# A change to a kernel

A Trainium2 kernel in Tile for eight cores. Each change is traced through the code before it is run; then its result is given, and at the end why.

## The inputs

From the reference program:

~~~python
D_MODEL = 1024
BATCH = 1
SEQ = 512
DEPTH = 1
GRID_W = 64
MIX_WIDTH = D_MODEL
NA_HEADS = 8
NA_WIDTH = MIX_WIDTH // 2
NA_HEAD_DIM = NA_WIDTH // NA_HEADS
NA_WIN_ROWS = 8
NA_WIN_COLS = 16
HG_HEADS = 4
HG_WIDTH = MIX_WIDTH // 4
HG_VAL_DIM = HG_WIDTH // HG_HEADS
HG_KEY_DIM = 64
HG_KWIDTH = HG_HEADS * HG_KEY_DIM
HG_CHUNK = 64
MEM_TOKENS = 256
MEM_HEADS = 4
MEM_WIDTH = MIX_WIDTH // 4
MEM_HEAD_DIM = MEM_WIDTH // MEM_HEADS
IN_SPLITS = (NA_WIDTH, NA_WIDTH, NA_WIDTH,
             HG_KWIDTH, HG_KWIDTH, HG_KWIDTH,
             HG_WIDTH, HG_WIDTH,
             MEM_WIDTH)
IN_WIDTH = sum(IN_SPLITS)
PEER_HEADS = 8
PEER_NKEYS = 128
PEER_TOPK = 16
PEER_QDIM = 256
N_EXPERTS = PEER_NKEYS * PEER_NKEYS
PEER_BLOCK = 128
RMS_EPS = 1e-6
kernel_name = 'hybrid_natten_hgrn2_memxattn_peer_encoder'
_drawn_inputs = setup_float32
def setup_float32(seed: int = 0) -> dict:
    key = jax.random.key(0)
    ks = jax.random.split(key, 16)
    nrm = lambda k, shape, scale: jax.random.normal(k, shape, jnp.float32) * scale
    return {
        'x': nrm(ks[0], (BATCH, SEQ, D_MODEL), 1.0),
        'mem': nrm(ks[1], (BATCH, MEM_TOKENS, D_MODEL), 1.0),
        'attn_norm_g': 1.0 + nrm(ks[2], (DEPTH, D_MODEL), 0.02),
        'w_in': nrm(ks[3], (DEPTH, D_MODEL, IN_WIDTH), D_MODEL ** -0.5),
        'na_rpb': nrm(ks[4], (DEPTH, NA_HEADS, 2 * NA_WIN_ROWS - 1, 2 * NA_WIN_COLS - 1), 0.1),
        'hg_lower_bound': nrm(ks[5], (2, DEPTH + 1, HG_KWIDTH), 0.1),
        'hg_out_norm_g': 1.0 + nrm(ks[6], (DEPTH, HG_WIDTH), 0.02),
        'mem_norm_g': 1.0 + nrm(ks[7], (DEPTH, D_MODEL), 0.02),
        'w_mem_kv': nrm(ks[8], (DEPTH, D_MODEL, 2 * MEM_WIDTH), D_MODEL ** -0.5),
        'w_out': nrm(ks[9], (DEPTH, MIX_WIDTH, D_MODEL), MIX_WIDTH ** -0.5),
        'ffn_norm_g': 1.0 + nrm(ks[10], (DEPTH, D_MODEL), 0.02),
        'peer_w_query': nrm(ks[11], (DEPTH, D_MODEL, PEER_HEADS * PEER_QDIM), D_MODEL ** -0.5),
        'peer_sub_keys': nrm(ks[12], (DEPTH, PEER_HEADS, 2, PEER_NKEYS, PEER_QDIM // 2), (PEER_QDIM // 2) ** -0.5),
        'peer_u': nrm(ks[13], (DEPTH, N_EXPERTS, D_MODEL), D_MODEL ** -0.5),
        'peer_v': nrm(ks[14], (DEPTH, N_EXPERTS, D_MODEL), 0.5),
        'final_norm_g': 1.0 + nrm(ks[15], (D_MODEL,), 0.02),
    }
def setup_float32(seed=0):
    import zlib
    import numpy as np
    out = dict(_drawn_inputs(seed))
    spreads = {}
    factors = {'hg_out_norm_g': 13.135,
     'mem_norm_g': 5.814,
     'final_norm_g': 8.187,
     'na_rpb': 6.743,
     'ffn_norm_g': 3.519}
    for name, (base, spread) in spreads.items():
        noise = np.random.default_rng([zlib.crc32(name.encode()), seed]).standard_normal(out[name].shape)
        drawn = base * np.exp(spread * noise) if base else spread * noise
        out[name] = __import__('jax').numpy.asarray(drawn.astype(out[name].dtype))
    for name, factor in factors.items():
        out[name] = (out[name] * factor).astype(out[name].dtype)
    return out
def setup_inputs():
    return {k: jnp.asarray(v).astype(jnp.bfloat16) for k, v in setup_float32(0).items()}
~~~

## The kernel

This version passes the check below. Parts that the changes do not touch are left out, as marked.

~~~python
import heapq
import ml_dtypes
import numpy as np
import concourse.bass as bass
from concourse import mybir
BF = mybir.dt.bfloat16
F32 = mybir.dt.float32
I32 = mybir.dt.int32
U32 = mybir.dt.uint32
U16 = mybir.dt.uint16
ALU = mybir.AluOpType
ACT = mybir.ActivationFunctionType
AX = mybir.AxisListType
GROUPS = [list(range(8))]
EPS = 1e-6
# ... lines 16 to 22 left out
C_FLIP, C_NAM, C_CAUS, C_IOTA, C_SEL, C_KEY, C_CODE, C_END = 0, 128, 192, 448, 576, 640, 896, 996
# ... lines 24 to 26 left out
def _cand_codes():
    code = []
    for a0, na, nb in CAND_ROWS:
        for a in range(a0, a0 + na):
            for b in range(nb):
                code.append(a * 16 + b)
    return np.array(code, dtype=np.int32)
def _table():
    eye = np.eye(128, dtype=np.float32)
# ... lines 36 to 38 left out
    namask = np.tile(np.where(inwin, 0.0, -30000.0)[::-1], (2, 1))
    flip = np.kron(np.eye(2), np.eye(64)[::-1])
# ... lines 41 to 44 left out
    code = np.tile(_cand_codes(), (128, 1))
    words = lambda a: np.ascontiguousarray(a).view(ml_dtypes.bfloat16)
    table = np.zeros((8, 128, C_END), dtype=ml_dtypes.bfloat16)
    for c in range(8):
        parts = [_bf(flip), _bf(namask), words(causal), _bf(iota),
                 _bf(eye[:, (c % 2) * 64:(c % 2) * 64 + 64]), words(key), words(code)]
        table[c] = np.concatenate(parts, axis=1)
    return table
def _merge(*chains):
    heap = [(t, n, c) for n, (t, c) in enumerate(chains)]
    heapq.heapify(heap)
    while heap:
        t, n, c = heapq.heappop(heap)
        dt = next(c, None)
        if dt is not None:
            heapq.heappush(heap, (t + dt, n, c))
def kernel(tc, ins, outs):
    nc = tc.nc
    out = outs[0]
# ... lines 64 to 72 stand in the diff
    both = [np.concatenate([eye_f, 0 * eye_f], axis=1), np.concatenate([0 * eye_f, eye_f[::-1]], axis=1)]
    perm_d = nc.inline_tensor(_bf(np.stack([both[c % 2] for c in range(8)])), name="c_perm")
    eye_d = nc.inline_tensor(_bf(np.eye(128)), name="c_eye")
    rpb_d = nc.dram_tensor("rpb_pad", [1, 640], BF)
    x, mem, w_in = ins["x"][0], ins["mem"][0], ins["w_in"][0]
    w_kv, w_out, w_q = ins["w_mem_kv"][0], ins["w_out"][0], ins["peer_w_query"][0]
    u_sh, v_sh = ins["peer_u"][0], ins["peer_v"][0]
    def sync_after(inst, earlier, why):
        tc.add_manual_dep(inst.ins, earlier.ins.name,
                          mybir.DependencyInfo(mybir.DependencyClass.Sync, mybir.DependencyReason.DATA), reason=why)
    A2A = "R P S F -> S P R F"
    AG = "R P F -> S P R F"
    with tc.sbuf_pool(name="const", bufs=1) as cp, \
         tc.sbuf_pool(name="big", bufs=1) as bp, \
         tc.psum_pool(name="ps", bufs=8) as pp:
# ... lines 88 to 102 stand in the diff
        tab = cp.tile([128, C_END], BF, name="tab")
        eyet = cp.tile([128, 128], BF, name="eyet")
        eye = eyet[:]
        permt = cp.tile([128, 2, 128], BF, name="permt")
        perm = permt[:]
        flip = tab[:, C_FLIP:C_FLIP + 128]
        namask = tab[:, C_NAM:C_NAM + 64]
        causal = tab[:, C_CAUS:C_CAUS + 256].bitcast(I32)
        iota = tab[:, C_IOTA:C_IOTA + 128]
        sel = tab[:, C_SEL:C_SEL + 64]
        key = tab[:, C_KEY:C_KEY + 256].bitcast(I32)
        code = tab[:, C_CODE:C_CODE + 2 * NCAND].bitcast(I32)
# ... lines 115 to 117 left out
        wo = bp.tile([128, 8, 1024], BF, name="wo")
        wq = bp.tile([128, 8, 256], BF, name="wq")
        sk = bp.tile([128, 2, 128], BF, name="sk")
        xo = bp.tile([64, 1024], BF, name="xo")
# ... lines 122 to 129 stand in the diff
            for _ in range(n):
                if utq[0] >= 32:
                    return
                e, hf = utq[0] // 2, utq[0] % 2
                utq[0] += 1
                pt = bank([128, 4, 128], BF)
                for kk_ in range(4):
                    k = hf * 4 + kk_
                    T.transpose(out=pt[:, kk_, :], in_=us[:, e, k * 128:(k + 1) * 128], identity=eye)
                (V.tensor_copy if hf and both else S.copy)(out=uT[:, hf * 4:hf * 4 + 4, e * 128:(e + 1) * 128], in_=pt[:])
# ... lines 140 to 189 stand in the diff
            wcols(448, 2816 + hh * 64)
            big = []
            def throttled(dst, src, depth=3):
                d_ = SP.dma_start(out=dst, in_=src)
                if len(big) >= depth:
                    sync_after(d_, big[-depth], "few loads in flight beside the exchanges")
                big.append(d_)
            SP.dma_start(out=xo[:], in_=x[bass.ds(pid * 64, 64), :])
            for hf in range(2):
                for q in range(2):
                    throttled(wo[hf * 64:hf * 64 + 64, q * 4:q * 4 + 4, :],
                              w_out[hf * 512 + q * 256:hf * 512 + q * 256 + 256, :].rearrange("(r p) d -> p r d", p=64))
            SP.dma_start(out=sk[:], in_=ins["peer_sub_keys"][0][bass.ds(pid, 1), :, :, :].rearrange("o c n q -> (o n) c q"))
            throttled(us[:, 0:1, :], u_sh[0:128, :].rearrange("(e p) d -> p e d", p=128))
            throttled(us[:, 1:2, :], u_sh[128:256, :].rearrange("(e p) d -> p e d", p=128))
            throttled(wq[:], w_q[:, bass.ds(pid * 256, 256)].rearrange("(k p) c -> p k c", p=128))
            for e in range(2, 16):
                throttled(us[:, e:e + 1, :], u_sh[e * 128:e * 128 + 128, :].rearrange("(e p) d -> p e d", p=128))
            junk = cp.tile([128, 1024], BF, name="junk")
# ... lines 209 to 247 stand in the diff
                pzv = bank([128, 4, 64])
                for i in range(4):
                    for k in range(8):
                        T.matmul(pzv[:, i, :], lhsT=hT[:, k, i * 128:(i + 1) * 128], rhs=wz[:, k, 0:64], start=(k == 0), stop=(k == 7))
                yield 1.4
# ... lines 253 to 262 stand in the diff
                    hf, bl = j // 2, j % 2
                    for e, b in enumerate((j, 3 - j)):
# ... lines 265 to 291 stand in the diff
                lf = wp.tile([128, 256], F32, name="lf")
# ... lines 293 to 299 stand in the diff
                bb3 = bb[:].rearrange("p (c t) -> p c t", t=32)
                yield 0.7
                dl = wp.tile([128, 8, 32], F32, name="dl")
                V.tensor_tensor(out=dl[:], in0=bb3[:, :, 31:32].to_broadcast([128, 8, 32]), in1=bb3, op=ALU.subtract)
                dec = wp.tile([128, 16], F32, name="dec")
                for vh in range(2):
                    for hf in range(2):
                        S.activation(out=dec[vh * 64:vh * 64 + 64, hf * 8:hf * 8 + 8], in_=bb3[hf * 64:hf * 64 + 64, :, 31], func=ACT.Exp)
# ... lines 308 to 337 stand in the diff
                        for vh in range(2):
                            T.matmul(pu[vh * 64:vh * 64 + 64, :, j * 4 + q], lhsT=kn[:, q, j, :], rhs=vn[:, j, vh * 32:vh * 32 + 32],
                                     start=True, stop=True, skip_group_check=True)
                S.activation(out=ek[:], in_=dd[:], func=ACT.Exp, scale=-1.0)
                S.activation(out=eq[:], in_=dd[:], func=ACT.Exp)
                yield 0.7
                kt = wp.tile([128, 256], BF, name="kt")
                V.tensor_tensor(out=kt[:], in0=kk[:], in1=ek[:], op=ALU.mult)
                for vh in range(2):
                    for hf in range(2):
                        S.activation(out=eb[vh * 64:vh * 64 + 64, hf * 256:hf * 256 + 256], in_=bb[hf * 64:hf * 64 + 64, :], func=ACT.Exp)
                yield 0.4
                sst = wp.tile([128, 32, 16], BF, name="sst")
                V.tensor_tensor_scan(out=sst[:].rearrange("p v c -> p (v c)"), data0=decx[:].rearrange("p v c -> p (v c)"),
                                     data1=pu[:].rearrange("p v c -> p (v c)"), initial=0.0, op0=ALU.mult, op1=ALU.add)
                qt = wp.tile([128, 256], BF, name="qt")
                pq2 = pqd[:].rearrange("p a b -> p (a b)")
                for hf in range(2):
                    rows = slice(hf * 64, hf * 64 + 64)
                    V.tensor_tensor(out=qt[rows, :], in0=pq2[rows, hf * 256:hf * 256 + 256], in1=eq[rows, :], op=ALU.mult)
                q2 = wp.tile([128, 512], BF, name="q2")
                V.tensor_tensor(out=q2[:], in0=pq2, in1=eb[:], op=ALU.mult)
                yield 1.6
                pas = []
                for hf in range(2):
                    rows = slice(hf * 64, hf * 64 + 64)
                    pa = bank([128, 2, 128])
                    for bl in range(2):
                        cs = slice(bl * 128, bl * 128 + 128)
                        T.matmul(pa[:, bl, :], lhsT=kt[rows, cs], rhs=qt[rows, cs], start=True, stop=True)
                    pas.append(pa)
                yield 0.8
                for hf in range(2):
                    V.copy_predicated(out=atm[:, hf * 2:hf * 2 + 2, :], mask=causal.unsqueeze(1).to_broadcast([128, 2, 128]), data=pas[hf][:])
# ... lines 372 to 374 left out
                for vh in range(2):
                    vsl = slice(vh * 32, vh * 32 + 32)
                    po = bank([128, 4, 32])
                    for j in range(4):
                        T.matmul(po[:, j, :], lhsT=atm[:, j, :], rhs=vn[:, j, vsl], start=(j == 0), stop=False, skip_group_check=True)
                    for j in range(4):
                        for q in range(4):
                            c = j * 4 + q
                            if c:
                                T.matmul(po[q * 32:q * 32 + 32, j, :], lhsT=q2[vh * 64:vh * 64 + 64, c * 32:c * 32 + 32],
                                         rhs=sst[vh * 64:vh * 64 + 64, :, c - 1], start=False, stop=True, skip_group_check=True,
                                         tile_position=(vh * 64, q * 32))
                    (V.tensor_copy if vh else S.copy)(out=osb[:, :, vsl], in_=po[:])
                yield 1.2
                pot = bank([128, 512])
                for j in range(4):
                    for e, b in enumerate((j, 3 - j)):
                        T.matmul(pot[64:128, j * 128:(j + 1) * 128], lhsT=osb[:, b, :], rhs=perm[:, e, :], start=(e == 0), stop=(e == 1),
                                 tile_position=(0, 64))
                pv2 = pot[64:128, :].rearrange("p (s t) -> p s t", s=8)
                S.copy(out=send_hg[64:128, 0:4, 0:64], in_=pv2[:, 0:4])
                V.tensor_copy(out=send_hg[64:128, 4:8, 0:64], in_=pv2[:, 4:8])
                yield 0.5
# ... lines 398 to 411 stand in the diff
                yield 0.8
            def na_tile(i):
                psx = bank([128, 512])
                j0 = 6 - 2 * i
                T.matmul(psx[:], lhsT=flip, rhs=bm2[:, j0 * 64:j0 * 64 + 512], start=True, stop=False)
                T.matmul(psx[:], lhsT=qT[:, i * 128:(i + 1) * 128], rhs=kT[:], start=False, stop=True)
                yield 1.0
                nm = rp.tile([128, 1], F32, name="nm")
                V.tensor_reduce(out=nm[:], in_=psx[:], axis=AX.X, op=ALU.max, negate=True)
                yield 0.75
                pr = rp.tile([128, 512], BF, name="pr")
                sm = rp.tile([128, 1], F32, name="sm")
                S.activation(out=pr[:], in_=psx[:], func=ACT.Exp, bias=nm[:], accum_out=sm[:])
                yield 0.8
                V.reciprocal(out=sm[:], in_=sm[:])
                ptp = bank([128, 4, 128], BF)
                for kb in range(4):
                    T.transpose(out=ptp[:, kb, :], in_=pr[:, kb * 128:(kb + 1) * 128], identity=eye)
                yield 0.6
                PTi = rp.tile([128, 4, 128], BF, name="PTi")
                (V.tensor_copy if i % 2 else S.copy)(out=PTi[:], in_=ptp[:])
                yield 0.6
                pon = bank([128, 64])
                for kb in range(4):
                    T.matmul(pon[:], lhsT=PTi[:, kb, :], rhs=zN[:, kb, 0:64], start=(kb == 0), stop=(kb == 3))
                yield 0.4
                S.activation(out=ona[:, i, :], in_=pon[:], func=ACT.Copy, scale=sm[:])
                yield 0.2
            def na_out():
                pna = bank([64, 512], BF)
                for i in range(4):
                    T.transpose(out=pna[:, i * 128:(i + 1) * 128], in_=ona[:, i, :], identity=eye)
                yield 0.4
                V.tensor_copy(out=send_na[:], in_=pna[:].rearrange("p (s t) -> p s t", s=8))
# ... lines 446 to 462 stand in the diff
                        T.transpose(out=pt[:, k, :], in_=ms[:, i, k * 128:(k + 1) * 128], identity=eye)
# ... lines 464 to 480 stand in the diff
                    rhs = hT[:, k, :].rearrange("p (s t) -> p s t", s=8)[:, :, bass.ds(par * 32, 32)]
                    T.matmul(pzd[:].rearrange("p (s t) -> p s t", s=8), lhsT=wz[:, k, 384:512], rhs=rhs, start=(k == 0), stop=(k == 7))
                yield 1.2
                mqT = wp.tile([64, 256], BF, name="mqT")
                s8 = lambda a: a.rearrange("p (s t) -> p s t", s=8)
                mine = s8(rT[:])[:, :, bass.ds(par * 32, 32)]
                V.scalar_tensor_tensor(out=s8(mqT[:]), in0=s8(pzd[64:128, :]), scalar=0.125, in1=mine[64:128], op0=ALU.mult, op1=ALU.mult)
# ... lines 488 to 494 stand in the diff
                    T.matmul(pms[:, i, :], lhsT=mqT[:, i * 128:(i + 1) * 128], rhs=mkT[:], start=True, stop=True)
                S.activation(out=sg[:], in_=sg[:], func=ACT.Exp, scale=-1.0)
                yield 0.4
                nmm = wp.tile([128, 2], F32, name="nmm")
                V.tensor_reduce(out=nmm[:], in_=pms[:], axis=AX.X, op=ALU.max, negate=True)
                yield 0.2
                S.activation(out=sg[:], in_=sg[:], func=ACT.Ln, bias=1.0)
# ... lines 502 to 504 left out
                for i in range(2):
                    S.activation(out=mp[:, i, :], in_=pms[:, i, :], func=ACT.Exp, bias=nmm[:, i:i + 1], accum_out=smm[:, i:i + 1])
                yield 0.3
                S.activation(out=sg[:], in_=sg[:], func=ACT.Exp, scale=-1.0)
                yield 0.3
                V.reciprocal(out=smm[:], in_=smm[:])
# ... lines 511 to 517 stand in the diff
                    for m in range(2):
                        T.transpose(out=pmt[:, m, i * 128:(i + 1) * 128], in_=mp[:, i, m * 128:(m + 1) * 128], identity=eye)
                yield 0.6
                mPT = wp.tile([128, 2, 256], BF, name="mPT")
                V.tensor_copy(out=mPT[:], in_=pmt[:])
# ... lines 523 to 534 stand in the diff
            skT = bp.tile([128, 2, 128], BF, name="skT")
            V.tensor_copy(out=skT[:], in_=pst[:])
        with tc.manual_schedule(), \
             tc.sbuf_pool(name="workb", bufs=1, reuse_waits="tile") as wp, \
             tc.sbuf_pool(name="rotb", bufs=2, reuse_waits="tile") as rp:
            px = bank([128, 8, 64])
            for dt in range(8):
                T.matmul(px[:, dt, :], lhsT=xo[:, dt * 128:(dt + 1) * 128], rhs=eye[0:64, 0:64], start=(dt == 0), stop=False, skip_group_check=True)
# ... lines 543 to 545 left out
            with tc.collective(replica_groups=GROUPS, shared_outs=[mixT[:], recv_hg[:]], sems=3) as cc:
                i0 = cc.remote_dma_broadcast_einops(mix_me, send_me[64:128], remote_sem=cc.sems[0], rearrange=A2A)
                i1 = cc.remote_dma_broadcast_einops(mixT[0:64], send_na[:], remote_sem=cc.sems[1], rearrange=A2A)
                i2 = cc.remote_dma_broadcast_einops(recv_hg[64:128], send_hg[64:128], remote_sem=cc.sems[2], rearrange=A2A)
# ... lines 550 to 553 left out
            R = slice(64, 128)
# ... lines 555 to 562 left out
            V.tensor_tensor(out=hgo[R], in0=rv[:, :, 0, 0:64], in1=rv[:, :, 1, 0:64], op=ALU.add)
            hsq = wp.tile([128, 256], BF, name="hsq")
            hgof = hgo[R].rearrange("p a b -> p (a b)")
            V.tensor_tensor(out=hsq[R], in0=hgof, in1=hgof, op=ALU.mult)
            phs = bank([128, 256])
            T.matmul(phs[R, :], lhsT=ones[R, 0:64], rhs=hsq[R, :], start=True, stop=True, tile_position=(64, 64))
            px_in((6, 7))
            hrs = wp.tile([128, 256], F32, name="hrs")
            rstd_of(hrs[R, :], phs[R, :], 64, rows=R)
            hg2 = wp.tile([128, 4, 64], F32, name="hg2")
            V.tensor_tensor(out=hg2[R].rearrange("p h (q t) -> p h q t", q=2), in0=rv[:, :, :, 64:96],
                            in1=hgn[R].unsqueeze(2).unsqueeze(3).to_broadcast([64, 4, 2, 32]), op=ALU.mult)
            V.tensor_tensor(out=hgo[R], in0=hgo[R], in1=hg2[R], op=ALU.mult)
            V.tensor_tensor(out=mixT[R, 0:4, :], in0=hgo[R], in1=hrs[R].rearrange("p (h t) -> p h t", h=4), op=ALU.mult)
# ... lines 577 to 579 left out
            S.activation(out=xsq[:], in_=px[:], func=ACT.Square)
            xg = wp.tile([128, 8, 64], F32, name="xg")
            V.tensor_tensor(out=xg[:], in0=px[:], in1=gff.unsqueeze(2).to_broadcast([128, 8, 64]), op=ALU.mult)
            u_transposes(1)
            pss = bank([128, 64])
            for k in range(8):
                T.matmul(pss[:], lhsT=ones[:], rhs=xsq[:, k, :], start=(k == 0), stop=(k == 7))
            r1 = wp.tile([128, 64], F32, name="r1")
            rstd_of(r1[:], pss[:], 1024)
            h2m = wp.tile([128, 8, 64], BF, name="h2m")
            V.tensor_tensor(out=h2m[:], in0=xg[:], in1=r1[:].unsqueeze(1).to_broadcast([128, 8, 64]), op=ALU.mult)
            x1T = wp.tile([128, 8, 64], F32, name="x1T")
            S.copy(out=x1T[:], in_=px[:])
# ... lines 593 to 599 left out
            def dense1(e):
# ... lines 601 to 605 left out
                d_ = SP.dma_start(out=vs[:, e:e + 1, :], in_=v_sh[e * 128:(e + 1) * 128, :].rearrange("(e p) d -> p e d", p=128))
                if e > 1:
                    sync_after(d_, gelus[e - 2], "spread the loads of v")
                gelus.append(g_)
# ... lines 610 to 614 left out
            def routing():
                qph = wp.tile([128, 2, 512], BF, name="qph")
                qpl = wp.tile([128, 2, 512], BF, name="qpl")
                for c in range(2):
# ... lines 619 to 622 left out
                    S.copy(out=qph[:, c, :], in_=pqf)
                    V.tensor_tensor(out=qpl[:, c, :], in0=pqf, in1=qph[:, c, :], op=ALU.subtract)
# ... lines 625 to 627 left out
                for i2 in range(2):
                    psc = bank([128, 4, 128])
                    for ii in range(2):
                        for c in range(2):
                            cs = slice((i2 * 2 + ii) * 128, (i2 * 2 + ii + 1) * 128)
                            T.matmul(psc[:, ii * 2 + c, :], lhsT=qph[:, c, cs], rhs=skT[:, c, :], start=True, stop=False)
                            T.matmul(psc[:, ii * 2 + c, :], lhsT=qpl[:, c, cs], rhs=skT[:, c, :], start=False, stop=True)
                    V.scalar_tensor_tensor(out=scv[:, i2 * 4:i2 * 4 + 4, :].bitcast(I32), in0=psc[:].bitcast(I32), scalar=-128,
                                           in1=key.unsqueeze(1).to_broadcast([128, 4, 128]), op0=ALU.bitwise_and, op1=ALU.bitwise_or)
                def top16(js, src, dst):
                    for j in js:
                        V.max(out=dst(j)[:, 0:8], in_=src(j))
                    for j in js:
                        V.match_replace(out=src(j), in_to_replace=dst(j)[:, 0:8], in_values=src(j), imm_value=POOL_NEG)
                    for j in js:
                        V.max(out=dst(j)[:, 8:16], in_=src(j))
# ... lines 644 to 652 left out
                for a0, na, nb in CAND_ROWS:
                    o = cand[:, :, off:off + na * nb].rearrange("p i (a b) -> p i a b", a=na)
                    V.tensor_tensor(out=o, in0=top[:, :, 0, a0:a0 + na].unsqueeze(3).to_broadcast([128, 4, na, nb]),
                                    in1=top[:, :, 1, 0:nb].unsqueeze(2).to_broadcast([128, 4, na, nb]), op=ALU.add)
                    off += na * nb
                V.scalar_tensor_tensor(out=cand[:].bitcast(I32), in0=cand[:].bitcast(I32), scalar=-256,
                                       in1=code.unsqueeze(1).to_broadcast([128, 4, NCAND]), op0=ALU.bitwise_and, op1=ALU.bitwise_or)
# ... lines 660 to 666 left out
                V.tensor_copy(out=cab[:], in_=ca[:].unsqueeze(3).to_broadcast([128, 2, 64, 2]))
                pick = wp.tile([128, 4, 3, 16], BF, name="pick")
                gx = wp.tile([128, 4, 16], F32, name="gx")
                V.tensor_tensor(out=gx[:], in0=best[:], in1=best[:, :, 0:1].to_broadcast([128, 4, 16]), op=ALU.subtract)
                yield 3.0
                S.activation(out=gx[:], in_=gx[:], func=ACT.Exp)
                gs = wp.tile([128, 4], F32, name="gs")
                ohs = [rp.tile([128, 4, 16, 16], BF, name="oh") for _ in range(2)]
                for c in range(2):
                    V.tensor_tensor(out=ohs[c][:].rearrange("p i k (a d) -> p (i k) a d", d=2), in0=cab[:, c].unsqueeze(2).to_broadcast([128, 64, 8, 2]),
                                    in1=iota[:, 0:16].rearrange("p (a d) -> p a d", d=2).unsqueeze(1).to_broadcast([128, 64, 8, 2]), op=ALU.is_equal)
                for c in range(2):
                    V.tensor_tensor(out=ohs[c][:], in0=ohs[c][:], in1=tkb[:, :, c, :].unsqueeze(2).to_broadcast([128, 4, 16, 16]), op=ALU.mult)
                for c in range(2):
                    with nc.allow_low_precision(reason="one nonzero integer below 128 per sum"):
                        V.tensor_reduce(out=pick[:, :, c, :], in_=ohs[c][:], axis=AX.X, op=ALU.add)
                V.tensor_reduce(out=gs[:], in_=gx[:], axis=AX.X, op=ALU.add)
                V.reciprocal(out=gs[:], in_=gs[:])
                V.tensor_tensor(out=pick[:, :, 2, :], in0=gx[:], in1=gs[:].unsqueeze(2).to_broadcast([128, 4, 16]), op=ALU.mult)
                pick2 = wp.tile([128, 4, 2, 48], BF, name="pick2")
                V.tensor_copy(out=pick2[:], in_=pick[:].rearrange("p i a c -> p i (a c)").unsqueeze(2).to_broadcast([128, 4, 2, 48]))
# ... lines 688 to 699 left out
                pkTr.append(pkT)
                V.tensor_copy(out=pkT[:], in_=ppk[:].unsqueeze(3).to_broadcast([128, 3, 64, 2]))
# ... lines 702 to 704 left out
            def gates(q):
                pkT = pkTr[0]
                ts = slice(q * 16, q * 16 + 16)
                ob = wo[:, q % 2 * 4:q % 2 * 4 + 2, :].rearrange("p a (b c) -> p (a b) c", c=128)
                oa = wo[:, q % 2 * 4 + 2:q % 2 * 4 + 4, :].rearrange("p a (b c) -> p (a b) c", c=128)
                io = iota.rearrange("p (a d) -> p a d", d=2).unsqueeze(1).to_broadcast([128, 16, 64, 2])
                dup = lambda a: pkT[:, a, ts, :].unsqueeze(2).to_broadcast([128, 16, 64, 2])
# ... lines 712 to 715 left out
                V.tensor_tensor(out=oa4, in0=oa4, in1=dup(2), op=ALU.mult)
                yield 3.4
                gsend = rp.tile([128, 8, 16, 16], BF, name="gsend", tag="gs")
                grecv = rp.tile([128, 8, 16, 16], BF, name="grecv", tag="gr")
                for t4 in range(4):
# ... lines 721 to 723 left out
                    S.copy(out=gsend[:].rearrange("p s e t -> p t s e")[:, t4 * 4:t4 * 4 + 4],
# ... lines 725 to 732 left out
            def gate_mult(q, e0, e1):
                ts = slice(q * 16, q * 16 + 16)
                V.tensor_tensor(out=ge[:, e0:e1, :, ts], in0=ge[:, e0:e1, :, ts],
                                in1=grecvs[q][:, :, e0:e1].rearrange("p r e t -> p e r t"), op=ALU.mult)
# ... lines 737 to 743 left out
            _merge((0.0, routing()), (0.1, dense1_chain()), (19.5, gate_chain()))
# ... lines 745 to 804 left out
~~~

## The check

Each version is built for the chip and then run in the instruction-level simulator with its race detector on. The run must end, and the outputs must be finite and agree with the reference within bounds. A version can fail by a data race, a semaphore race, a deadlock, NaN or inf, wrong values, a read of memory that it has not written, or a refusal by the build. The simulator fills memory that was never written with NaN and refuses most reads of bytes that still belong to an earlier tile. Tile gives a tile its slot at its first write; tiles of one tag take their slots in the order in which the code first writes them, while other ready work may be reordered; a deadlock over slots is found when the kernel is built.

## Change 1, to the kernel above

~~~diff
--- before.py
+++ after.py
@@ -64,9 +64,6 @@
     V, S, P, T = nc.vector, nc.scalar, nc.gpsimd, nc.tensor
     SP = nc.sync
     S.preload_act_table_set("natural_log_exp_and_others")
-    pid = nc.partition_id()
-    par = pid % 2
-    hh = pid // 2
     table_d = nc.inline_tensor(_table(), name="c_table")
     zero_d = nc.inline_tensor(_bf(np.zeros((2, 64))), name="c_zero")
     eye_f = np.eye(128, dtype=np.float32)
@@ -88,15 +85,11 @@
         def bank(shape, dt=F32):
             return pp.tile(shape, dt, name="bk", tag="bk")
         epsc = cp.tile([128, 1], F32, name="epsc")
-        V.memset(epsc[:], EPS)
         ones = cp.tile([128, 128], BF, name="ones")
-        V.memset(ones[:], 1.0)
         startm = cp.tile([128, 8, 32], F32, name="startm")
-        V.memset(startm[:], 1.0)
-        V.memset(startm[:, :, 0:1], 0.0)
-        gr = cp.tile([30, 128], BF, name="gr")
-        V.memset(gr[:], 0.0)
+        gr = cp.tile([28, 128], BF, name="gr")
         ga = cp.tile([8, 128], BF, name="ga")
+        glb = cp.tile([2, 128], BF, name="glb")
         def rstd_of(r, ss, n, rows=slice(0, 128)):
             S.activation(out=r, in_=ss, func=ACT.Ln, scale=1.0 / n, bias=epsc[rows, :])
             S.activation(out=r, in_=r, func=ACT.Exp, scale=-0.5)
@@ -122,8 +115,9 @@
         send_na = bp.tile([64, 8, 64], BF, name="send_na")
         send_me = bp.tile([128, 8, 32], BF, name="send_me")
         send_hg = bp.tile([128, 8, 96], BF, name="send_hg")
-        gcol = cp.tile([128, 30], F32, name="gcol")
-        gme, gff, gfin, hgn, lbr = gcol[:, 0:8], gcol[:, 8:16], gcol[:, 16:24], gcol[:, 24:28], gcol[:, 28:30]
+        gcol = cp.tile([128, 28], F32, name="gcol")
+        gme, gff, gfin, hgn = gcol[:, 0:8], gcol[:, 8:16], gcol[:, 16:24], gcol[:, 24:28]
+        lbr = cp.tile([128, 2], F32, name="lbr")
         gat = cp.tile([128, 8], F32, name="gat")
         utq = [0]
         def u_transposes(n=1, both=True):
@@ -140,50 +134,63 @@
         with tc.manual_schedule(), \
              tc.sbuf_pool(name="work", bufs=1) as wp, tc.sbuf_pool(name="rot", bufs=4) as rp:
             hT = wp.tile([128, 8, 512], BF, name="hT")
-            zeros = hT[:, 0, :]
-            V.memset(zeros, 0.0)
             eb = wp.tile([128, 512], F32, name="eb")
-            def warm(n):
-                pw = bank([128, 512])
-                for _ in range(n):
-                    T.matmul(pw[:], lhsT=ones[:], rhs=zeros, start=True, stop=True)
             xs = wp.tile([128, 4, 1024], BF, name="xs")
             wz = wp.tile([128, 8, 512], BF, name="wz")
             ms = wp.tile([128, 2, 1024], BF, name="ms")
             wk = wp.tile([128, 8, 128], BF, name="wk")
             bt = wp.tile([128, 14, 64], BF, name="bt")
+            kn = wp.tile([128, 4, 4, 64], BF, name="kn")
+            atm = wp.tile([128, 4, 128], BF, name="atm")
+            bm = wp.tile([128, 14, 64], BF, name="bm")
+            onesf = wp.tile([128, 128], F32, name="onesf")
+            def rows8(dst, nm):
+                src = ins[nm] if nm == "final_norm_g" else ins[nm][0]
+                P.dma_start(out=dst, in_=src[:].rearrange("(k p) -> k p", p=128) if nm == "final_norm_g" else src.rearrange("(k p) -> k p", p=128))
+            V.memset(ones[:], 1.0)
+            V.memset(epsc[:], EPS)
+            V.memset(gr[:], 0.0)
+            V.memset(startm[:], 1.0)
+            V.memset(startm[:, :, 0:1], 0.0)
+            rows8(ga[:], "attn_norm_g")
+            for i in range(4):
+                SP.dma_start(out=xs[:, i, :], in_=x[i * 128:(i + 1) * 128, :])
+                if i == 0:
+                    SP.dma_start(out=eye, in_=eye_d[:, :])
+            pid = nc.partition_id()
+            par = pid % 2
+            hh = pid // 2
+            def warm(n):
+                pw = bank([128, 128])
+                for _ in range(n):
+                    T.matmul(pw[:], lhsT=ones[:], rhs=ones[:], start=True, stop=True)
             def wcols(col, st):
                 return SP.dma_start(out=wz[:, :, col:col + 64], in_=w_in[:, bass.ds(st, 64)].rearrange("(k p) c -> p k c", p=128))
-            def rows8(dst, nm):
-                src = ins[nm] if nm == "final_norm_g" else ins[nm][0]
-                P.dma_start(out=dst, in_=src.rearrange("(k p) -> k p", p=128) if nm != "final_norm_g" else src[:].rearrange("(k p) -> k p", p=128))
-            SP.dma_start(out=xs[:, 0, :], in_=x[0:128, :])
-            SP.dma_start(out=eye, in_=eye_d[:, :])
-            for i in range(1, 4):
-                SP.dma_start(out=xs[:, i, :], in_=x[i * 128:(i + 1) * 128, :])
             P.dma_start(out=bass.AP(rpb_d[:, :].tensor, 0, [[529, 2], [1, 64]]), in_=zero_d[:, :])
             P.dma_start(out=rpb_d[0:1, 64:529], in_=ins["na_rpb"][0].rearrange("h a b -> h (a b)")[bass.ds(pid, 1), :])
-            rows8(ga[:], "attn_norm_g")
             for hf in range(2):
-                P.dma_start(out=gr[28:30, hf * 64:hf * 64 + 64],
+                P.dma_start(out=glb[:, hf * 64:hf * 64 + 64],
                             in_=ins["hg_lower_bound"][bass.ds(par, 1), :, bass.ds(hh * 64, 64)].rearrange("o l c -> (o l) c"))
             rows8(gr[0:8, :], "mem_norm_g")
-            base = rpb_d[:, :]
-            for rr in range(2):
-                src = bass.AP(base.tensor, 64 + (1 - rr) * 31 - 48, [[1, 64], [31, 14], [1, 64]])
-                P.dma_start(out=bt[rr * 64:(rr + 1) * 64, :, :], in_=src)
             rows8(gr[8:16, :], "ffn_norm_g")
             rows8(gr[16:24, :], "final_norm_g")
             P.dma_start(out=gr[24:28, 64:128], in_=ins["hg_out_norm_g"][0].rearrange("(h v) -> h v", v=64))
+            P.memset(onesf[:], 1.0)
+            P.memset(kn[:], 0.0)
+            P.memset(atm[:], 0.0)
             wcols(64, 1792 + par * 256 + hh * 64)
             SP.dma_start(out=perm, in_=perm_d[bass.ds(pid, 1), :, :].rearrange("o p (e a) -> (o p) e a", e=2))
             wcols(128, 1536 + hh * 64)
             wcols(192, 2304 + hh * 64)
-            SP.dma_start(out=ms[:], in_=mem.rearrange("(m p) d -> p m d", p=128))
             wcols(256, pid * 64)
             wcols(320, 512 + pid * 64)
+            base = rpb_d[:, :]
+            for rr in range(2):
+                src = bass.AP(base.tensor, 64 + (1 - rr) * 31 - 48, [[1, 64], [31, 14], [1, 64]])
+                SP.dma_start(out=bt[rr * 64:(rr + 1) * 64, :, :], in_=src)
+            SP.dma_start(out=tab[:], in_=table_d[bass.ds(pid, 1), :, :].rearrange("o p c -> (o p) c"))
+            SP.dma_start(out=ms[:], in_=mem.rearrange("(m p) d -> p m d", p=128))
             wcols(0, 1024 + pid * 64)
-            SP.dma_start(out=tab[:], in_=table_d[bass.ds(pid, 1), :, :].rearrange("o p c -> (o p) c"))
             SP.dma_start(out=wk[:, :, 0:64], in_=w_kv[:, bass.ds(hh * 64, 64)].rearrange("(k p) c -> p k c", p=128))
             SP.dma_start(out=wk[:, :, 64:128], in_=w_kv[:, bass.ds(256 + hh * 64, 64)].rearrange("(k p) c -> p k c", p=128))
             wcols(384, 2560 + hh * 64)
@@ -209,39 +216,57 @@
             zN = wp.tile([128, 4, 256], BF, name="zN")
             rx = wp.tile([128, 4], F32, name="rx")
             rT = wp.tile([128, 512], F32, name="rT")
-            onesf = wp.tile([128, 128], F32, name="onesf")
             diag = eb[:].rearrange("p (i t) -> p i t", i=4)
-            P.memset(onesf[:], 1.0)
             lbf = cp.tile([128, 3], F32, name="lbf")
-            warm(4)
+            warm(34)
             pga = bank([128, 8], BF)
             T.transpose(out=pga[:], in_=ga[:], identity=eye[0:8, 0:8])
             V.tensor_copy(out=gat[:], in_=pga[:])
+            plb = bank([128, 2], BF)
+            pzf = bank([128, 4, 64])
             for i in range(4):
                 S.activation(out=junk[:], in_=xs[:, i, :], func=ACT.Square, accum_out=rx[:, i:i + 1])
+                if i == 2:
+                    rstd_of(rx[:, 0:3], rx[:, 0:3], 1024)
                 sl = slice(i * 128, i * 128 + 128)
                 pt = bank([128, 8, 128], BF)
                 for k in range(8):
                     T.transpose(out=pt[:, k, :], in_=xs[:, i, k * 128:(k + 1) * 128], identity=eye)
                 V.tensor_tensor(out=hT[:, :, sl], in0=pt[:], in1=gat[:].unsqueeze(2).to_broadcast([128, 8, 128]), op=ALU.mult)
-            rstd_of(rx[:], rx[:], 1024)
-            pzf = bank([128, 4, 64])
+            rstd_of(rx[:, 3:4], rx[:, 3:4], 1024)
+            T.transpose(out=plb[:], in_=glb[:], identity=eye[0:2, 0:2])
+            V.tensor_copy(out=lbr[:], in_=plb[:])
+            V.tensor_tensor(out=lbf[:, 0:1], in0=lbr[:, 1:2], in1=lbr[:, 0:1], op=ALU.subtract)
+            S.activation(out=lbf[:, 1:2], in_=lbf[:, 0:1], func=ACT.Exp)
             for i in range(4):
                 for k in range(8):
                     T.matmul(pzf[:, i, :], lhsT=hT[:, k, i * 128:(i + 1) * 128], rhs=wz[:, k, 64:128], start=(k == 0), stop=(k == 7))
             for i in range(4):
                 V.tensor_scalar(out=zN[:, i, 64:128], in0=pzf[:, i, :], scalar1=rx[:, i:i + 1], scalar2=-80.0, op0=ALU.mult, op1=ALU.max)
+            V.tensor_scalar(out=lbf[:, 1:2], in0=lbf[:, 1:2], scalar1=1.0, scalar2=None, op0=ALU.add)
+            V.reciprocal(out=lbf[:, 0:1], in_=lbf[:, 1:2])
+            V.tensor_scalar(out=lbf[:, 1:2], in0=lbf[:, 0:1], scalar1=-1.0, scalar2=1.0, op0=ALU.mult, op1=ALU.add)
+            V.tensor_scalar(out=lbf[:, 2:3], in0=lbf[:, 1:2], scalar1=-1.0, scalar2=None, op0=ALU.mult)
+            P.tensor_tensor(out=diag, in0=eye.unsqueeze(1).to_broadcast([128, 4, 128]), in1=rx[:].unsqueeze(2).to_broadcast([128, 4, 128]), op=ALU.mult)
+            P.tensor_tensor(out=bm[:], in0=bt[:], in1=namask.unsqueeze(1).to_broadcast([128, 14, 64]), op=ALU.add)
             pzq = bank([128, 4, 128])
-            for i in range(4):
-                for k in range(8):
-                    T.matmul(pzq[:, i, :], lhsT=hT[:, k, i * 128:(i + 1) * 128], rhs=wz[:, k, 128:256], start=(k == 0), stop=(k == 7))
+            def zq():
+                for i in range(4):
+                    for k in range(8):
+                        T.matmul(pzq[:, i, :], lhsT=hT[:, k, i * 128:(i + 1) * 128], rhs=wz[:, k, 128:256], start=(k == 0), stop=(k == 7))
+                yield 1.6
+                V.tensor_tensor(out=zN[:, :, 128:256], in0=pzq[:], in1=rx[:].unsqueeze(2).to_broadcast([128, 4, 128]), op=ALU.mult)
+            def gains():
+                pgc = bank([128, 28], BF)
+                T.transpose(out=pgc[:], in_=gr[:], identity=eye[0:28, 0:28])
+                yield 0.4
+                V.tensor_copy(out=gcol[:], in_=pgc[:])
+                P.tensor_tensor(out=wk[:], in0=wk[:], in1=gme.unsqueeze(2).to_broadcast([128, 8, 128]), op=ALU.mult)
             def row_scales():
-                for i in range(4):
-                    V.tensor_scalar(out=diag[:, i, :], in0=eye, scalar1=rx[:, i:i + 1], scalar2=None, op0=ALU.mult)
                 prt = bank([128, 4, 128])
                 for i in range(4):
                     T.matmul(prt[:, i, :], lhsT=onesf[:], rhs=diag[:, i, :], start=True, stop=True)
-                yield 1.2
+                yield 1.3
                 S.copy(out=rT[:], in_=prt[:].rearrange("p a b -> p (a b)"))
                 yield 0.5
             def na_v():
@@ -253,10 +278,19 @@
                 V.tensor_tensor(out=zN[:, :, 0:64], in0=pzv[:], in1=rx[:].unsqueeze(2).to_broadcast([128, 4, 64]), op=ALU.mult)
                 yield 0.5
             vn = wp.tile([128, 4, 64], BF, name="vn")
-            kn = wp.tile([128, 4, 4, 64], BF, name="kn")
-            atm = wp.tile([128, 4, 128], BF, name="atm")
-            P.memset(kn[:], 0.0)
-            P.memset(atm[:], 0.0)
+            pv_ = bank([128, 4, 64])
+            pqd = bank([128, 4, 128])
+            def hg_qv():
+                for j in range(4):
+                    for e, b in enumerate((j, 3 - j)):
+                        T.matmul(pv_[:, j, :], lhsT=perm[:, e, :], rhs=zN[:, b, 192:256], start=(e == 0), stop=(e == 1))
+                yield 0.4
+                S.copy(out=vn[:], in_=pv_[:])
+                for j in range(4):
+                    for h2_ in range(2):
+                        for e, b in enumerate((j, 3 - j)):
+                            T.matmul(pqd[h2_ * 64:h2_ * 64 + 64, j, :], lhsT=zN[:, b, 128:192], rhs=perm[:, e, :], start=(e == 0), stop=(e == 1))
+                yield 0.5
             def hgrn():
                 pf_ = bank([128, 2, 128])
                 for j in range(4):
@@ -265,27 +299,8 @@
                         T.matmul(pf_[hf * 64:(hf + 1) * 64, bl, :], lhsT=zN[:, b, 64:128], rhs=perm[:, e, :], start=(e == 0), stop=(e == 1))
                 fg = wp.tile([128, 256], F32, name="fg")
                 S.activation(out=fg[:], in_=pf_[:].rearrange("p a b -> p (a b)"), func=ACT.Exp, scale=-1.0)
-                V.tensor_tensor(out=zN[:, :, 128:256], in0=pzq[:], in1=rx[:].unsqueeze(2).to_broadcast([128, 4, 128]), op=ALU.mult)
-                pgc = bank([128, 30], BF)
-                T.transpose(out=pgc[:], in_=gr[:], identity=eye[0:30, 0:30])
-                V.tensor_copy(out=gcol[:], in_=pgc[:])
-                V.tensor_tensor(out=lbf[:, 0:1], in0=lbr[:, 1:2], in1=lbr[:, 0:1], op=ALU.subtract)
-                S.activation(out=lbf[:, 1:2], in_=lbf[:, 0:1], func=ACT.Exp)
-                V.tensor_scalar(out=lbf[:, 1:2], in0=lbf[:, 1:2], scalar1=1.0, scalar2=None, op0=ALU.add)
-                V.reciprocal(out=lbf[:, 0:1], in_=lbf[:, 1:2])
-                V.tensor_scalar(out=lbf[:, 1:2], in0=lbf[:, 0:1], scalar1=-1.0, scalar2=1.0, op0=ALU.mult, op1=ALU.add)
-                V.tensor_scalar(out=lbf[:, 2:3], in0=lbf[:, 1:2], scalar1=-1.0, scalar2=None, op0=ALU.mult)
                 yield 0.4
                 S.activation(out=fg[:], in_=fg[:], func=ACT.Ln, bias=1.0)
-                pv_ = bank([128, 4, 64])
-                for j in range(4):
-                    for e, b in enumerate((j, 3 - j)):
-                        T.matmul(pv_[:, j, :], lhsT=perm[:, e, :], rhs=zN[:, b, 192:256], start=(e == 0), stop=(e == 1))
-                pqd = bank([128, 4, 128])
-                for j in range(4):
-                    for h2_ in range(2):
-                        for e, b in enumerate((j, 3 - j)):
-                            T.matmul(pqd[h2_ * 64:h2_ * 64 + 64, j, :], lhsT=zN[:, b, 128:192], rhs=perm[:, e, :], start=(e == 0), stop=(e == 1))
                 yield 0.45
                 S.activation(out=fg[:], in_=fg[:], func=ACT.Exp, scale=-1.0)
                 yield 0.45
@@ -293,7 +308,6 @@
                 S.activation(out=lf[:], in_=fg[:], func=ACT.Ln, scale=lbf[:, 1:2], bias=lbf[:, 0:1])
                 kk = wp.tile([128, 256], F32, name="kk")
                 V.tensor_scalar(out=kk[:], in0=fg[:], scalar1=lbf[:, 2:3], scalar2=lbf[:, 1:2], op0=ALU.mult, op1=ALU.add)
-                S.copy(out=vn[:], in_=pv_[:])
                 yield 0.6
                 bb = wp.tile([128, 256], F32, name="bb")
                 V.tensor_tensor_scan(out=bb[:], data0=startm[:].rearrange("p c t -> p (c t)"), data1=lf[:], initial=0.0, op0=ALU.mult, op1=ALU.add)
@@ -308,30 +322,25 @@
                 yield 0.4
                 S.activation(out=dl[:], in_=dl[:], func=ACT.Exp)
                 dd = wp.tile([128, 256], F32, name="dd")
-                V.tensor_tensor(out=dd[:].rearrange("p (c t) -> p c t", t=32), in0=bb3, in1=bb3[:, :, 15:16].to_broadcast([128, 8, 32]), op=ALU.subtract)
+                P.tensor_tensor(out=dd[:].rearrange("p (c t) -> p c t", t=32), in0=bb3, in1=bb3[:, :, 15:16].to_broadcast([128, 8, 32]), op=ALU.subtract)
+                P.tensor_scalar(out=dd[:], in0=dd[:], scalar1=-80.0, scalar2=80.0, op0=ALU.max, op1=ALU.min)
                 yield 0.45
                 k2 = wp.tile([128, 256], BF, name="k2")
                 V.tensor_tensor(out=k2[:], in0=kk[:], in1=dl[:].rearrange("p c t -> p (c t)"), op=ALU.mult)
-                V.tensor_scalar(out=dd[:], in0=dd[:], scalar1=-80.0, scalar2=80.0, op0=ALU.max, op1=ALU.min)
                 V.memset(dec[:, 0:1], 0.0)
                 decx = wp.tile([128, 32, 16], F32, name="decx")
                 P.tensor_copy(out=decx[:], in_=dec[:].unsqueeze(1).to_broadcast([128, 32, 16]))
                 yield 0.5
-                pks = []
-                for hf in range(2):
-                    rows = slice(hf * 64, hf * 64 + 64)
-                    pk = bank([128, 2, 64], BF)
-                    for bl in range(2):
-                        T.transpose(out=pk[:, bl, :], in_=k2[rows, bl * 128:bl * 128 + 128], identity=eye[rows, rows])
-                    pks.append(pk)
+                pk = bank([128, 2, 2, 64], BF)
+                for bl in range(2):
+                    T.transpose(out=pk[:, bl].rearrange("p a b -> p (a b)"), in_=k2[:, bl * 128:bl * 128 + 128], identity=eye)
                 eq = wp.tile([128, 256], F32, name="eq")
                 ek = wp.tile([128, 256], F32, name="ek")
                 yield 0.3
                 for q in range(4):
                     qs = slice(q * 32, q * 32 + 32)
-                    S.copy(out=kn[qs, q, 0:2, :], in_=pks[0][qs])
-                    V.tensor_copy(out=kn[qs, q, 2:4, :], in_=pks[1][qs])
-                yield 0.8
+                    (V.tensor_copy if q % 2 else S.copy)(out=kn[qs, q].rearrange("p (hf bl) k -> p bl hf k", hf=2), in_=pk[qs])
+                yield 0.6
                 pu = bank([128, 32, 16])
                 for j in range(4):
                     for q in range(4):
@@ -398,14 +407,11 @@
             qT = wp.tile([64, 512], BF, name="qT")
             kT = wp.tile([64, 512], BF, name="kT")
             ona = wp.tile([128, 4, 64], BF, name="ona")
-            bm = wp.tile([128, 14, 64], BF, name="bm")
             bm2 = bm[:].rearrange("p a b -> p (a b)")
             def na_qk():
                 pqk = bank([128, 512])
                 for k in range(8):
                     T.matmul(pqk[:], lhsT=wz[:, k, 256:384], rhs=hT[:, k, :], start=(k == 0), stop=(k == 7))
-                P.tensor_tensor(out=bm[:], in0=bt[:], in1=namask.unsqueeze(1).to_broadcast([128, 14, 64]), op=ALU.add)
-                P.tensor_tensor(out=wk[:], in0=wk[:], in1=gme.unsqueeze(2).to_broadcast([128, 8, 128]), op=ALU.mult)
                 yield 2.2
                 V.scalar_tensor_tensor(out=qT[:], in0=pqk[0:64, :], scalar=0.125, in1=rT[0:64, :], op0=ALU.mult, op1=ALU.mult)
                 V.tensor_tensor(out=kT[:], in0=pqk[64:128, :], in1=rT[64:128, :], op=ALU.mult)
@@ -446,17 +452,9 @@
                 yield 0.5
             mT = wp.tile([128, 8, 256], BF, name="mT")
             mkT = wp.tile([64, 256], BF, name="mkT")
-            mv = wp.tile([128, 2, 64], BF, name="mv")
+            kv = wp.tile([128, 2, 128], BF, name="kv")
             rm = wp.tile([128, 2], F32, name="rm")
-            def mem_kv():
-                for i in range(2):
-                    S.activation(out=junk[:], in_=ms[:, i, :], func=ACT.Square, accum_out=rm[:, i:i + 1])
-                    yield 1.1
-                rstd_of(rm[:], rm[:], 1024)
-                yield 0.4
-                for i in range(2):
-                    V.tensor_scalar(out=ms[:, i, :], in0=ms[:, i, :], scalar1=rm[:, i:i + 1], scalar2=None, op0=ALU.mult)
-                    yield 0.5
+            def mem_t():
                 for i in range(2):
                     pt = bank([128, 8, 128], BF)
                     for k in range(8):
@@ -464,17 +462,25 @@
                     yield 0.7
                     (V.tensor_copy if i else S.copy)(out=mT[:, :, i * 128:(i + 1) * 128], in_=pt[:])
                     yield 0.5
-                pmk = bank([64, 256])
-                for k in range(8):
-                    T.matmul(pmk[:], lhsT=wk[:, k, 0:64], rhs=mT[:, k, :], start=(k == 0), stop=(k == 7))
-                yield 1.2
-                V.tensor_copy(out=mkT[:], in_=pmk[:])
-                pmv = bank([128, 2, 64])
+            def mem_kv():
+                for i in range(2):
+                    S.activation(out=junk[:], in_=ms[:, i, :], func=ACT.Square, accum_out=rm[:, i:i + 1])
+                    yield 1.1
+                rstd_of(rm[:], rm[:], 1024)
+                yield 0.4
+                pkv = bank([128, 2, 128])
                 for i in range(2):
                     for k in range(8):
-                        T.matmul(pmv[:, i, :], lhsT=mT[:, k, i * 128:(i + 1) * 128], rhs=wk[:, k, 64:128], start=(k == 0), stop=(k == 7))
-                yield 0.8
-                S.copy(out=mv[:], in_=pmv[:])
+                        T.matmul(pkv[:, i, :], lhsT=mT[:, k, i * 128:(i + 1) * 128], rhs=wk[:, k, :], start=(k == 0), stop=(k == 7))
+                yield 1.1
+                for i in range(2):
+                    S.activation(out=kv[:, i, :], in_=pkv[:, i, :], func=ACT.Copy, scale=rm[:, i:i + 1])
+                yield 0.5
+                pmk = bank([64, 256], BF)
+                for i in range(2):
+                    T.transpose(out=pmk[:, i * 128:(i + 1) * 128], in_=kv[:, i, 0:64], identity=eye)
+                yield 0.3
+                V.tensor_copy(out=mkT[:], in_=pmk[:])
                 yield 0.1
                 pzd = bank([128, 256])
                 for k in range(8):
@@ -488,7 +494,7 @@
                 zg = wp.tile([64, 256], F32, name="zg")
                 V.tensor_tensor(out=s8(zg[:]), in0=s8(pzd[0:64, :]), in1=mine[0:64], op=ALU.mult)
                 sg = wp.tile([64, 256], F32, name="sgate")
-                V.tensor_scalar(out=sg[:], in0=zg[:], scalar1=-80.0, scalar2=None, op0=ALU.max)
+                P.tensor_scalar(out=sg[:], in0=zg[:], scalar1=-80.0, scalar2=None, op0=ALU.max)
                 yield 0.6
                 pms = bank([128, 2, 256])
                 for i in range(2):
@@ -511,7 +517,7 @@
                 for i in range(2):
                     V.tensor_scalar(out=mp[:, i, :], in0=mp[:, i, :], scalar1=smm[:, i:i + 1], scalar2=None, op0=ALU.mult)
                 yield 0.5
-                V.tensor_tensor(out=send_hg[64:128, :, 64:96], in0=zg[:].rearrange("p (s t) -> p s t", s=8),
+                P.tensor_tensor(out=send_hg[64:128, :, 64:96], in0=zg[:].rearrange("p (s t) -> p s t", s=8),
                                 in1=sg[:].rearrange("p (s t) -> p s t", s=8), op=ALU.mult)
                 pmt = bank([128, 2, 256], BF)
                 for i in range(2):
@@ -523,12 +529,13 @@
                 yield 0.5
                 pmo = bank([128, 256])
                 for m in range(2):
-                    T.matmul(pmo[64:128, :], lhsT=mv[:, m, :], rhs=mPT[:, m, :], start=(m == 0), stop=(m == 1), tile_position=(0, 64))
+                    T.matmul(pmo[64:128, :], lhsT=kv[:, m, 64:128], rhs=mPT[:, m, :], start=(m == 0), stop=(m == 1), tile_position=(0, 64))
                 yield 0.5
                 V.tensor_copy(out=send_me[64:128], in_=pmo[64:128, :].rearrange("p (s t) -> p s t", s=8))
                 yield 0.4
-            _merge((18.8, hgrn()), (18.9, row_scales()), (21.4, na_qk()), (23.7, na_v()), (24.4, na_tile(0)), (25.3, na_tile(1)),
-                   (26.2, na_tile(2)), (27.1, na_tile(3)), (31.6, na_out()), (21.5, mem_kv()))
+            _merge((16.8, hgrn()), (16.9, zq()), (18.6, row_scales()), (19.0, hg_qv()), (19.8, na_qk()), (20.2, gains()),
+                   (20.5, mem_kv()), (20.0, mem_t()), (23.0, na_tile(0)), (23.4, na_v()),
+                   (23.9, na_tile(1)), (24.8, na_tile(2)), (25.7, na_tile(3)), (31.0, na_out()))
             pst = bank([128, 2, 128], BF)
             for c in range(2):
                 T.transpose(out=pst[:, c, :], in_=sk[:, c, :], identity=eye)
~~~

### Trace

1. Hunks in order.
 - a) `pid`, `par`, `hh` move down. The memsets leave the const block. `gr` and `gcol` shrink from 30 to 28, with new tiles `glb` [2,128] and `lbr` [128,2].
 - b) Load block: `kn`, `atm`, `bm`, `onesf` are created early. `warm` uses `ones`. The two `bt` loads go from the P queue to SP, and `tab` moves.
 - c) Front: 34 warm matmuls, `plb`, rstd split in two, `lbf` arithmetic early, `diag` and `bm` on P. `pzq` is now filled in `zq()`, and `gains()` is new.
 - d) `hg_qv()` takes `pv_`, `pqd`, `vn` out of `hgrn`. `dd` goes to P. One `pk` bank replaces two.
 - e) Memory branch: `mem_t`, and a joint `kv` tile with the scale applied late. `sg` clamp and gate product go to P.
 - f) New `_merge` times.

2. Names. `pid` is now bound after the loads of `xs` and `eye`. The printed code before it (`rows8(ga[:], ...)`, `x[i * 128:...]`, `eye_d[:, :]`) uses none of the three names. `wcols`, the rpb load and `glb` come later. This closes on the order of lines.

3. Gains. `ga` is filled over all 8 rows by one DMA. `gr` is zeroed by `V.memset(gr[:], 0.0)`, then rows 0:8, 8:16, 16:24 and 24:28 (columns 64:128) are loaded, so the transpose with `eye[0:28, 0:28]` reads only written bytes. `glb` gets columns 0:64 and 64:128 from the two trips. Its rows l=0,1 become `lbr` columns 0,1, and `lbr[:, 1:2] - lbr[:, 0:1]` keeps its old meaning. The bf16 transposes write 2, 8 and 28 columns, all even, so the paired half-word writes stated by the Trainium skill on PSUM land in place.

4. `bt` through DRAM. P writes elements 0..63 and 529..592 (zeros) and 64..528 (table). SP now reads from 64+31-48=47 for rr=0, up to 47+63+403+63=576, and from 16 for rr=1. All bytes read are written.
 Is SP ordered after P? The DMA page of the Trainium skill says that not even one queue orders a DMA that reads what an earlier one wrote; a completion semaphore is needed. The old P-to-P pair therefore needed the same dependency. Both accesses name the same tensor (`base.tensor` is that of `rpb_d`), and Tile derives read-after-write dependencies from access history and places the waits. The write comes earlier in the code. That makes an ordered pair if the history covers this DRAM tensor; no printed line settles that, so a small risk stays open.
 No cycle arises: P's writes wait on nothing from SP, and P's `bm` add comes after P has issued them.

5. Front loop, i = 0..3. Trips 0, 1 and 2 fill `rx[:, 0:3]`, and at i=2 the rstd runs after that square. Trip 3 fills column 3, then `rstd_of(rx[:, 3:4], ...)`. Every column is converted exactly once, before `zN` and `diag` read it. `epsc` and `ones` are set at the top of the block. `diag` aliases `eb`: it is read at merge time 18.6, and `eb` is rewritten in `hgrn` at 22.35, later in code, so a tracked write-after-read. `bm` reads `bt` and `namask`, both loaded in earlier lines.

6. Merge by hand, for reads before writes.
 - `zq` 16.9, writes `zN[128:256]` at 18.5; `hg_qv` reads it at 19.0 and 19.4.
 - `hgrn` steps at 16.8, 17.2, 17.65, 18.1, 18.7, 19.4, 19.8, 20.25, 20.75, 21.05, 21.65, 22.35, 22.75, 24.35.
 - `vn` written 19.4, read 21.65. `pqd` written 19.4, read 22.75.
 - `row_scales` writes `rT` at 19.9; `na_qk` reads it at 22.0 and `na_tile(0)` starts at 23.0.
 - `gains` writes `gcol` and `wk` at 20.6; `mem_t` finishes `mT` at 21.9; `mem_kv` (20.5, 21.6, 22.7) reads both at 23.1.
 - `na_v` writes `zN[0:64]` at 24.8; tile 0 reads it at 26.75.
 - `na_tile(3)` writes `ona` at 29.85, `na_out` reads at 31.0.
 No read precedes its producer.

7. Could eight `bk` slots deadlock? Slots are taken at first write, so `pzq`, `pv_` and `pqd` hold nothing when declared. At 20.2 live are `pqd`, `pqk`, `pt`, `pgc`: four. At 21.65: `pqd`, `pqk`, second `pt`, `pu`: four. At 24.7: `psx0`, `psx1`, `pzv`, two `pas`, `pmk`: six. At 25.1: `psx1`, `psx2`, `pzd`, two `pas`: five. Later tiles hold a `psx` or a `ptp`/`pon` each, with `pms`, `po` or `pot` beside them. The counts taken stay under eight; lines 372-374 may hold a yield that moves the late `hgrn` steps, but those steps hold at most two banks at once.

8. `pk`. The full transpose gives `pk[t, bl, hf, k]`, as `k2` partitions are hf*64+k. The destination `kn[qs, q]` has j = hf*2+bl, viewed as `p bl hf k`. For q=0, bl=1, hf=0 this gives j=1, as the old `pks[0]` slice did. ScalarE (q even) and VectorE (q odd) read one bank in different quadrants, which the PSUM page allows, and Tile serializes same-bank pairs anyway. This closes.

9. Memory arithmetic. `mT` is now unnormalised, but the row scale commutes with the contraction: `pkv[:, i, :]` has tokens on partitions and `scale=rm[:, i:i + 1]` is per token. `wk` carries `gme` per feature. K columns 0:64 are transposed into `pmk` [64,256] BF; V columns 64:128 feed `pmo`. All of `kv` is written before either. The only change is rounding.

10. Operands on P. `diag`, `bm`, `dd`, `sg` and the gate product all read and write SBUF, so the ban on PSUM is kept: `zg` and `sg` are SBUF tiles made from `pzd` by VectorE. The `dd` subtract and clamp stay on the same partitions. The gate product reads partitions 0..63 and writes 64..127. The skill says each GpSimd core works on its native 16 partitions for `tensor_tensor`, and does not state whether a shifted output is refused; it is a residual doubt, not a found fault. Its inputs, `sg` after the last Exp and `zg`, come from other engines with tracked dependencies.

11. Space: `kv` adds 256 bytes, `glb` 256, `lbr` a few. The other tiles only move, so the growth is small.

12. Weighing. No certain fault emerged. The riskiest new access is the SP read of `rpb_d` after P's writes, ordered by the tracked dependency through `base.tensor`; the shifted GpSimd output comes next. Forecast: values, slots and order hold, and the version passes.

Verdict before the run: it passes the check (chance of passing: 80 in 100).

### Result

The version passed the check.

## Why change 1 passed

A near version produced NaN or inf:

~~~text
concourse.bass_interp.WorkerFailure: Worker process crashed during simulation: 1 (exit code 1), 2 (exit code 1), 3 (exit code 1), 4 (exit code 1), 5 (exit code 1), 6 (exit code 1), 7 (exit code 1), 8 (exit code 1)
Worker 1 raised bass_rust.NonfiniteError: bk_801 has 8192 nan elements, 25%
(The other workers' errors are in this exception's `raised`, and on stderr.)
~~~

From that version to this one:

~~~diff
--- before.py
+++ after.py
@@ -535,6 +535,6 @@
                 yield 0.4
             _merge((16.8, hgrn()), (16.9, zq()), (18.6, row_scales()), (19.0, hg_qv()), (19.8, na_qk()), (20.2, gains()),
-                   (20.5, mem_kv()), (21.0, mem_t()), (23.0, na_tile(0)), (23.4, na_v()),
-                   (23.9, na_tile(1)), (24.8, na_tile(2)), (25.7, na_tile(3)), (29.8, na_out()))
+                   (20.5, mem_kv()), (20.0, mem_t()), (23.0, na_tile(0)), (23.4, na_v()),
+                   (23.9, na_tile(1)), (24.8, na_tile(2)), (25.7, na_tile(3)), (31.0, na_out()))
             pst = bank([128, 2, 128], BF)
             for c in range(2):
~~~

The change rests on `_merge`: each chain's start plus its yields fixes the order in which lines are emitted, and Tile derives its dependencies from that order. `na_tile(3)` starts at 25.7. Its yields 1.0, 0.75, 0.8, 0.6, 0.6 and 0.4 put `S.activation(out=ona[:, i, :], ...)` at 29.85. `na_out` transposes all four `ona` blocks in its first step. Started at 31.0, it is emitted 1.15 after that write, so a tracked read-after-write holds.

The near version had `(29.8, na_out())`, 0.05 too early: the transpose of `ona[:, 3, :]` preceded its first write, and Tile derives no dependency of a read on a later write. One transposed block is 64 × 128 = 8192 elements, and `pna`, made by `bank([64, 512], BF)`, has 32768, so exactly 25% is NaN. The message names only `bk_801`; of the two moved chains only `na_out` was put ahead of its producer, and count and share fit `pna`.

The other differing time is not the cause. `mem_t` from 21.0 wrote its last `mT` half at 22.9, before `mem_kv` reads it at 23.1.

The kernel before the change had 27.1 and 31.6: write at 31.25, read after it. The deciding rule comes from the code (`_merge`) and the check's NaN fill.

The trace in hindsight. Step 6 decided it, with "`na_tile(3)` writes `ona` at 29.85, `na_out` reads at 31.0"; the recount agrees. One detail of step 10 is false: only `zg` is made from `pzd` by VectorE, while `sg` is made from `zg` by `P.tensor_scalar`. Both are SBUF tiles, so its conclusion about PSUM stands. Step 12 ranked `rpb_d` and the shifted Pool output as riskiest and passed over this 1.15 margin, the place the near version broke.

Step 4 left builder tracking of `rpb_d` open, and step 10 left open whether a shifted Pool output is refused. The pass settles both for the build and the simulator; a chip was not run. Step 7 leaned on left-out lines 372-374 for its later bank counts; the build found no slot deadlock.

To carry over. When start times in a `_merge` call change, add up each producer chain's yields to its last write and compare with the consumer's start plus its yields up to the read, because a reader emitted first gets no dependency on the later write.
